# A change to a kernel

A Trainium2 kernel in Tile. Each change is traced through the code before it is run; then its result is given, and at the end why.

## The inputs

From the reference program:

~~~python
D_MODEL = 1024
BATCH = 1
SEQ = 512
DEPTH = 2
N_A = DEPTH // 2
N_B = DEPTH - N_A
HEAD_DIM = 64
MEM_LEN = 256
N_MEM_HEADS = 4
MEM_WIDTH = N_MEM_HEADS * HEAD_DIM
MIX_WIDTH = D_MODEL - MEM_WIDTH
CONV_CH = MIX_WIDTH
CONV_WIDTH = 31
N_FOX_HEADS = MIX_WIDTH // HEAD_DIM
D_FF = 2816
FFN_CONV_WIDTH = 3
BLOCK_Q = 128
RMS_EPS = 1e-6
LN_EPS = 1e-5
GRID_W = 64
CHUNK = 128
Q_BLOCK = 128
D_A = D_MODEL // 2
H_A = 8
HD_A = D_A // H_A
D_B = D_MODEL // 2
H_B = D_B // HEAD_DIM
KV_HEADS = 2
Q_PER_KV = H_B // KV_HEADS
D_KV = KV_HEADS * HEAD_DIM
ROPE_AXIS_DIM = HEAD_DIM // 2
ROPE_THETA = 10000.0
EPS = 1e-6
SPLITS = (D_A, D_A, D_A, D_B, D_KV, D_KV, D_B)
D_IN = sum(SPLITS)
D_MIX = D_A + D_B
_drawn_inputs = setup_inputs
def setup_inputs(seed=0):
    out = dict(first_inputs(seed))
    for name, value in second_inputs(seed + 1).items():
        if name != "x":
            out[name + "_2"] = value
    return out
def setup_inputs(seed=0):
    import zlib
    import numpy as np
    out = dict(_drawn_inputs(seed))
    spreads = {}
    factors = {'ln_b': 2.724, 'g_mem': 6.029, 'ln_a_b_2': 3.948, 'q_norm_g_2': 8.0, 'k_norm_g_2': 8.0}
    for name, (base, spread) in spreads.items():
        noise = np.random.default_rng([zlib.crc32(name.encode()), seed]).standard_normal(out[name].shape)
        drawn = base * np.exp(spread * noise) if base else spread * noise
        out[name] = __import__('jax').numpy.asarray(drawn.astype(out[name].dtype))
    for name, factor in factors.items():
        out[name] = (out[name] * factor).astype(out[name].dtype)
    return out
~~~

## The kernel

This version passes the check below. Parts that the changes do not touch are left out, as marked.

~~~python
from collections import deque
from contextlib import ExitStack
import concourse.bass as bass
import concourse.tile as tile
from concourse import mybir
from concourse._compat import with_exitstack
F32 = mybir.dt.float32
F32R = mybir.dt.float32r
I32 = mybir.dt.int32
AF = mybir.ActivationFunctionType
ALU = mybir.AluOpType
AX = mybir.AxisListType
ENG = mybir.EngineType
S = 512
D = 1024
KD = 8
MEM = 256
DFF = 2816
NP = DFF // 128
CH = 768
TAPS = 31
STEPS = 6
TAP0 = 4 * STEPS
NT = TAPS - TAP0
VW = S + 32
VAW = 256 + 12
RMS_EPS = 1e-6
LN_EPS = 1e-5
GROUPS = [list(range(0, 6)), list(range(6, 12)), list(range(12, 17)), list(range(17, 22))]
def ffn_steps():
    steps, todo = [], []
    for g, pairs in enumerate(GROUPS):
        for n, i in enumerate(pairs):
            steps.append(("pair", i))
            if n >= 1:
                steps += todo[:3]
                todo = todo[3:]
        steps += todo
        todo = [("down", g, m) for m in range(8)]
    return steps + todo
def weight_plan():
    plan = []
    def add(*names, cols=1024):
        plan.extend((n, cols) for n in names)
    for i in range(3):
        add(f"ga.{i}", f"gg.{i}")
    add("mk0.0", "mk0.1", "mv0.0", "mv0.1", "qm0.0", "qm0.1")
    for i in range(3, 6):
        add(f"ga.{i}", f"gg.{i}")
    add(*[f"cd.{i}" for i in range(6)], cols=128 * STEPS)
    add("mk1.0", "mk1.1", "mv1.0", "mv1.1")
    for l in range(2):
        if l == 1:
            add("qm1.0", "qm1.1")
            add(*[f"q.{t}" for t in range(6)])
            add("va.0", "va.1", cols=3 * VAW)
            add("va.2", cols=2 * VAW)
            add("vb.0", "vb.1")
            add(*[f"k.{t}" for t in range(6)])
            add("vc.0", "vc.1")
        add(*[f"o{l}.{m}" for m in range(8)])
        for st in ffn_steps():
            if st[0] == "pair":
                add(f"ug{l}.{st[1]}", f"uv{l}.{st[1]}")
            else:
                add(f"dn{l}.{st[1]}.{st[2]}", cols=128 * len(GROUPS[st[1]]))
    for l in range(2):
        add(f"bk{l}")
        add(*[f"bq{l}.{t}" for t in range(4)])
        add(*[f"bw{l}.{c}" for c in range(4)])
# ... lines 71 to 74 left out
    offs, at = {}, 0
# ... lines 76 to 79 left out
PLAN, OFFS, WTOTAL = weight_plan()
ORDER = [n for n, _ in PLAN]
PCOLS = [
    ("g_mix", 16), ("b_glu", 12), ("w_dw_a", 6 * NT), ("b_dw_a", 6), ("ln_g", 6), ("ln_b", 6),
    ("g_kv", 8), ("b_f", 1), ("fq", 3), ("fk", 3), ("g_mem", 8), ("g_ffn", 16), ("w_dw_f", 2 * 44 * 3), ("b_dw_f", 88),
    ("g_final", 8), ("pre_g", 16), ("post_g", 16), ("qn", 2), ("kn", 2), ("onehot", 12), ("sel", 2),
    ("lng2", 8), ("lnb2", 8),
# ... lines 87 to 91 left out
PTOTAL = _at
OPB = 34
YB = 16
FOXS = (3,)
WRAW = 3
WLO = 3
WHI = 4
THB = 4
GF = 2
WARM = 16
VB = 3
TAIL = (4, 6, 4)
@with_exitstack
def two_blocks_kernel(ctx: ExitStack, tc: tile.TileContext, xT, memT, wflat, params, ident_d, mask_d,
                      rope, sbrow, pgrow, out):
    nc = tc.nc
    V, A, G, T = nc.vector, nc.scalar, nc.gpsimd, nc.tensor
    gp = ctx.enter_context(tc.tile_pool(name="gp", bufs=1))
    pp = ctx.enter_context(tc.tile_pool(name="pp", bufs=1, space=bass.MemoryType.PSUM))
    def op(dt=F32R, n="op"):
        return gp.tile([128, 512], dt, tag="op", name=n, bufs=OPB)
    def ps(tag, bufs):
        return pp.tile([128, 512], F32, tag=tag, name=tag, bufs=bufs)
    def ps_mm():
        return ps("mm", 4)
    def ps_s():
        return ps("s", 2)
    def ps_t():
        return ps("t", 2)
    def small(shape, n, bufs=4):
        return gp.tile(shape, F32, tag=n, name=n, bufs=bufs)
    prm = gp.tile([128, PTOTAL], F32, name="prm")
    gmix = gp.tile([128, 16], F32, name="gmix")
    ident = gp.tile([128, 128], F32, name="ident")
    identr = gp.tile([128, 128], F32R, name="identr")
    maskr = gp.tile([128, 128], F32R, name="maskr")
    mraw = op(F32, "mraw")[:, :128]
    ones = gp.tile([128, 128], F32, name="ones")
    onesr = gp.tile([128, 128], F32R, name="onesr")
    gfp = gp.tile([128, 8], F32, name="gfp")
    qg8 = gp.tile([128, 2], F32, name="qg8")
    x = [gp.tile([128, S], F32, name=f"x{k}") for k in range(KD)]
    def P(name, i=0, w=1):
        if name == "g_mix":
            return gmix[:, i:i + w]
        o = POFF[name][0] + i
        return prm[:, o:o + w]
    def tt(o, a, b, f):
        V.tensor_tensor(out=o, in0=a, in1=b, op=f)
    def stt(o, a, s, b, f0, f1):
        V.scalar_tensor_tensor(out=o, in0=a, scalar=s, in1=b, op0=f0, op1=f1)
    def ts(o, a, s1, f0, s2=None, f1=None):
        if f1 is None:
            V.tensor_scalar(out=o, in0=a, scalar1=s1, scalar2=None, op0=f0)
        else:
            V.tensor_scalar(out=o, in0=a, scalar1=s1, scalar2=s2, op0=f0, op1=f1)
    def act(o, a, f, **k):
        A.activation(out=o, in_=a, func=f, **k)
    def f32(ap):
        return ap.bitcast(F32)
    def mm(o, l, r, start, stop):
        T.matmul(out=o, lhsT=l, rhs=r, start=start, stop=stop)
    def mm3(o, lh, ll, rh, rl, start, stop):
        mm(o, lh, rh, start, False)
        mm(o, lh, rl, False, False)
        mm(o, ll, rh, False, stop)
    clock = [0]
    delayed = []
    back = deque()
    def later(n, fn):
        delayed.append((clock[0] + n, fn))
    def tick():
        clock[0] += 1
        while delayed and min(d[0] for d in delayed) <= clock[0]:
            i = min(range(len(delayed)), key=lambda j: delayed[j][0])
            delayed.pop(i)[1]()
        if back:
            back.popleft()()
    def flush():
        while delayed:
            i = min(range(len(delayed)), key=lambda j: delayed[j][0])
            delayed.pop(i)[1]()
    def drain():
        while back or delayed:
            tick()
    def run(gen, n=None):
        for _ in gen:
            tick()
            if n is not None:
                n -= 1
                if n == 0:
                    return False
        return True
    def chain(gens):
        for g in gens:
            yield from g
    def split(src, hi, lo, n=0):
        A.copy(hi, src)
        if n:
            later(n, lambda: tt(lo, src, f32(hi), ALU.subtract))
        else:
            tt(lo, src, f32(hi), ALU.subtract)
    def split_scaled(src, s, hi, lo, n=0):
        act(hi, src, AF.Copy, scale=s)
        if n:
            later(n, lambda: stt(lo, src, s, f32(hi), ALU.mult, ALU.subtract))
        else:
            stt(lo, src, s, f32(hi), ALU.mult, ALU.subtract)
    wat = {"dma": 0, "split": 0}
    raws, parts = {}, {}
    def wdma_to(i):
        while wat["dma"] <= min(i, len(ORDER) - 1):
            n = wat["dma"]
            off, c = OFFS[ORDER[n]]
            raws[n] = gp.tile([128, 1024], F32, tag="wraw", name="wraw", bufs=WRAW)
            nc.sync.dma_start(out=raws[n][:, :c], in_=wflat[off:off + 128 * c].rearrange("(p c) -> p c", p=128))
            wat["dma"] += 1
    def wsplit_to(i):
        while wat["split"] <= min(i, len(ORDER) - 1):
            n = wat["split"]
            wdma_to(n)
            if ORDER[n][:2] in ("cd", "ws"):
                return
            c = OFFS[ORDER[n]][1]
            raw = raws.pop(n)
            hi = gp.tile([128, 1024], F32R, tag="whi", name="whi", bufs=WHI)
            lo = gp.tile([128, 1024], F32R, tag="wlo", name="wlo", bufs=WLO)
            split(raw[:, :c], hi[:, :c], lo[:, :c])
            parts[n] = hi, lo
            wat["split"] += 1
            wdma_to(n + 2)
    def raw_weights(name):
        i = ORDER.index(name)
        assert wat["split"] == i
        wdma_to(i + 2)
        wat["split"] += 1
        return raws.pop(i)
    def weights(name):
        i = ORDER.index(name)
        wsplit_to(i)
        return i, parts.pop(i)
    def mt(name, ops, evac, ks=None):
        i, (hi, lo) = weights(name)
        o = ps_mm()
        n = len(ops)
        w = ops[0][0].shape[-1]
        for e, k in enumerate(ks or range(n)):
            c = slice(k * 128, (k + 1) * 128)
            mm3(o[:, :w], hi[:, c], lo[:, c], ops[k][0], ops[k][1], e == 0, e == n - 1)
            if e == 1:
                wsplit_to(i + 2)
            yield
        evac(o)
    def mts(names, ops, evacs):
        ws = []
        for n in names:
            i, w = weights(n)
            ws.append(w)
        os = [ps_mm() for _ in names]
        for k in range(KD):
            c = slice(k * 128, (k + 1) * 128)
            for (hi, lo), o in zip(ws, os):
                mm3(o, hi[:, c], lo[:, c], ops[k][0], ops[k][1], k == 0, k == KD - 1)
            yield
        wsplit_to(i + 2)
        for e, o in zip(evacs, os):
            e(o)
    def token_major(names, ops, width, per, evac):
        nb = ops[0][0].shape[-1] // 128
        os = [ps_mm() for _ in range(nb)]
        for c, n in enumerate(names):
            i, (hi, lo) = weights(n)
            for kk in range(min(per, KD - c * per)):
                k = c * per + kk
                w = slice(kk * width, (kk + 1) * width)
                for t in range(nb):
                    b = slice(t * 128, (t + 1) * 128)
                    mm3(os[t][:, :width], ops[k][0][:, b], ops[k][1][:, b], hi[:, w], lo[:, w],
                        k == 0, k == KD - 1)
                    if kk == 0 and t == 1:
                        wsplit_to(i + 2)
                    yield
        for t in range(nb):
            evac(t, os[t])
    def token_blocks(names, ops, width, per, evac):
        ws = []
        for n in names:
            i, w = weights(n)
            ws.append(w)
        for t in range(ops[0][0].shape[-1] // 128):
            o = ps_mm()
            b = slice(t * 128, (t + 1) * 128)
            for k in range(KD):
                hi, lo = ws[k // per]
                w = slice(k % per * width, (k % per + 1) * width)
                mm3(o[:, :width], ops[k][0][:, b], ops[k][1][:, b], hi[:, w], lo[:, w], k == 0, k == KD - 1)
                if k % 2:
                    yield
            if t == 2:
                wsplit_to(i + 1)
            evac(t, o)
    def colsum(srcs, rhs, w=1):
        nb = srcs[0].shape[-1] // 128
        o = ps_t()
        ov = o[:, :nb * len(srcs) * w].rearrange("p (b s w) -> p b s w", b=nb, w=w)
        for s, src in enumerate(srcs):
            for b in range(nb):
                mm(ov[:, b, s, :], src[:, b * 128:(b + 1) * 128], rhs, True, True)
        return ov
    def rsqrt(o, v):
        n = v.shape[-1]
        i = gp.tile([128, 40], I32, tag="rsi", name="rsi", bufs=1)[:, :n]
        t = gp.tile([128, 40], F32, tag="rst", name="rst", bufs=1)[:, :n]
        ts(i, v.bitcast(I32), 1, ALU.logical_shift_right)
        ts(o.bitcast(I32), i, -1.0, ALU.mult, float(0x5F3759DF), ALU.add)
        for _ in range(3):
            tt(t, o, o, ALU.mult)
            stt(t, t, -0.5, v, ALU.mult, ALU.mult)
            stt(o, t, 1.5, o, ALU.add, ALU.mult)
    def spread_a(r, w=128):
        nb = r.shape[1]
        R = gp.tile([128, 4, 128], F32, tag="spread", name="spread", bufs=1)
        V.tensor_copy(R[:, :nb, :].rearrange("p b (g w) -> p b g w", w=w),
                      r.unsqueeze(3).to_broadcast([128, nb, 128 // w, w]))
        return R, nb
    def spread_b(Rn, dst):
        R, nb = Rn
        o = ps_t()
        for b in range(nb):
            T.transpose(out=o[:, b * 128:(b + 1) * 128], in_=R[:, b, :], identity=ident)
        A.copy(dst, o[:, :nb * 128])
    def rb_tile():
        return gp.tile([128, S], F32, tag="rb", name="rb", bufs=1)
    class Sq:
        def __init__(self, n=S, tag="ss"):
            self.ss = gp.tile([128, n], F32, tag=tag, name=tag, bufs=1)
            self.n = n
            self.first = True
        def add(self, src, n=0, **k):
            if self.first:
                act(self.ss, src, AF.Square, **k)
                self.first = False
                return
            q = gp.tile([128, S], F32, tag="sq", name="sq", bufs=2)[:, :self.n]
            act(q, src, AF.Square, **k)
            if n:
                later(n, lambda: tt(self.ss, self.ss, q, ALU.add))
            else:
                tt(self.ss, self.ss, q, ALU.add)
    class Norm:
        def __init__(self, sq, d=D, eps=RMS_EPS):
            self.sq, self.d, self.eps = sq, d, eps
        def a(self):
            c = colsum([self.sq.ss], ones[:, 0:1])[:, :, 0, 0]
            n = c.shape[-1]
            v = small([128, 4], "var")
            self.r = small([128, 4], "rs4")
            ts(v[:, :n], c, 1.0 / self.d, ALU.mult, self.eps, ALU.add)
            rsqrt(self.r[:, :n], v[:, :n])
            self.R = spread_a(self.r[:, :n].unsqueeze(2))
        def b(self, dst=None):
            self.rb = rb_tile() if dst is None else dst
            spread_b(self.R, self.rb)
    def feed(k, gname, gi, sq=None, h=None, n=0):
        h = h or (op(), op())
        split_scaled(x[k], P(gname, gi + k), h[0], h[1], n)
        if sq is not None:
            sq.add(x[k], n)
        return h
    def residual(hs, sq, gname, gi):
        def done(m, o):
            tt(x[m], x[m], o, ALU.add)
            hs.append(feed(m, gname, gi, sq, None, 1))
        return done
    HALVES = ((slice(0, 64), slice(64, 128)), (slice(64, 128), slice(0, 64)))
    def stack_hi(src, tiles, dup):
        for hh, (r, o) in enumerate(HALVES):
            t = tiles[2 * hh] if dup else tiles[hh]
            A.copy(t[r], src[r])
            if dup:
                A.copy(t[o], src[r])
    def stack_lo(src, tiles, dup):
        for hh, (r, o) in enumerate(HALVES):
            if dup:
                h, l = tiles[2 * hh], tiles[2 * hh + 1]
                tt(l[r], src[r], f32(h[r]), ALU.subtract)
                A.copy(l[o], f32(l[r]))
            else:
                t = tiles[hh]
                tt(t[o], src[r], f32(t[r]), ALU.subtract)
    class Pair:
        def __init__(self, wp, nks, value, mask, sink):
            self.wp, self.nks, self.value, self.mask, self.sink = wp, nks, value, mask, sink
            self.nj = nks[-1] // 128
            self.scale = None
        def begin(self):
            self.sums = small([128, 8], "sums", 3)
            self.p = [[None] * 4 for _ in range(2)]
            self.t, self.turned = [None] * 2, [None] * 2
        def scores(self, hh, i):
            nk = self.nks[i]
            self.s = ps_s()
            q = slice(i * 128, (i + 1) * 128)
            terms = self.terms[hh]
            for a, (st, mv) in enumerate(terms):
                mm(self.s[:, :nk], st[:, q], mv[:, :nk], a == 0, a == len(terms) - 1 and not self.mask)
            if self.mask:
                mm(self.s[:, nk - 128:nk], identr, maskr, False, True)
        def maxima(self, hh, i):
            self.nm = small([128, 1], "nmx")
            V.reduce_max(out=self.nm, in_=self.s[:, :self.nks[i]], axis=AX.X, negate=True)
            if self.scale:
                tt(self.nm, self.nm, self.scale(hh, i), ALU.mult)
        def exps(self, hh, i):
            nk = self.nks[i]
            p = self.wp.tile([128, nk], F32, tag=f"p{i}", name=f"p{i}", bufs=3)
            self.p[hh][i] = p
            c = 4 * hh + i
            act(p, self.s[:, :nk], AF.Exp, bias=self.nm, scale=self.scale(hh, i) if self.scale else 1.0,
                accum_out=self.sums[:, c:c + 1])
        def first(self, j):
            return next(i for i, nk in enumerate(self.nks) if nk > j * 128)
        def turn(self, hh, j):
            i0 = self.first(j)
            self.t[hh] = ps_t()
            for i in range(i0, 4):
                T.transpose(out=self.t[hh][:, (i - i0) * 128:(i - i0 + 1) * 128],
                            in_=self.p[hh][i][:, j * 128:(j + 1) * 128], identity=ident)
        def turn_out(self, hh, j):
            w = (4 - self.first(j)) * 128
            th = self.wp.tile([128, S], F32, tag="th", name="th", bufs=THB)[:, :w]
            if hh == 0:
                A.copy(th, self.t[hh][:, :w])
            else:
                V.tensor_copy(th, self.t[hh][:, :w])
            self.turned[hh] = th
        def product(self, j):
            if j == 0:
                self.o = ps_mm()
            v = self.value(j)
            i0 = self.first(j) * 128
            for hh, (r, _) in enumerate(HALVES):
                mm(self.o[r, i0:], v[:, r], self.turned[hh], j == 0, j == self.nj - 1)
        def sums_a(self):
            ri = small([128, 8], "rinv", 2)
            V.reciprocal(out=ri, in_=self.sums)
            self.R = spread_a(ri.rearrange("p (h b) -> p b h", h=2), 64)
        def sums_b(self):
            self.rb = self.wp.tile([128, S], F32, tag="arb", name="arb", bufs=1)
            spread_b(self.R, self.rb)
        def finish(self):
            on = self.wp.tile([128, S], F32, tag="on", name="on", bufs=1)
            tt(on, self.o, self.rb, ALU.mult)
            self.sink(on)
    def attention(pairs, fill):
        for n in range(len(pairs) + 1):
# ... lines 448 to 451 left out
            for g in range(8):
# ... lines 453 to 475 left out
                if b and g == b.nj:
                    b.finish()
    def mem_attention(wp, qs, ks, vs, outs, qd_tile):
        pairs = []
        for t in range(2):
            def value(j, t=t):
                c = slice(j * 256 + t * 128, j * 256 + (t + 1) * 128)
                return vs[:, c]
            def sink(on, t=t):
                outs[t] = (op(), op())
                split(on, outs[t][0], outs[t][1], 1)
            p = Pair(wp, [256] * 4, value, False, sink)
            def prep(p=p, t=t):
                qd = [qd_tile() for _ in range(4)]
                stack_hi(qs[t], qd, True)
                stack_lo(qs[t], qd, True)
                p.terms = [[(qd[2 * hh + a], ks[t][:, hh * 256:(hh + 1) * 256]) for a in range(2)]
                           for hh in range(2)]
# ... lines 494 to 497 left out
    wp0 = ln0.enter_context(tc.tile_pool(name="l0", bufs=1, reuse_waits="tile"))
    dp = ln0.enter_context(tc.tile_pool(name="dram", bufs=1, space=bass.MemoryType.DRAM))
    part = ExitStack()
    wp = part.enter_context(tc.tile_pool(name="l0a", bufs=1, reuse_waits="tile"))
# ... lines 502 to 518 left out
    sq = Sq()
# ... lines 520 to 522 left out
    mem_ops = []
    mrb = wp0.tile([128, MEM], F32, name="mrb")
    def mem_feed(c):
        hi, lo = op(), op()
        for a in range(2):
            cs = slice(a * MEM, (a + 1) * MEM)
            m_sq.add(mem_raw[c][:, cs])
            split_scaled(mem_raw[c][:, cs], P("g_mem", 2 * c + a), hi[:, cs], lo[:, cs])
            mem_ops.append((hi[:, cs], lo[:, cs]))
# ... lines 532 to 535 left out
    def load(i):
        raws4[i] = wp0.tile([128, 4, VW - 4], F32, tag="vr", name="vr", bufs=3)
        for r in range(4):
            nc.gpsimd.dma_start(out=raws4[i][32 * r:32 * r + 32, :, :],
                                in_=parked[i].rearrange("(g c) n -> c g n", g=4)[:, :, r:r + VW - 4])
    def conv(i):
        w = raw_weights(f"cd.{i}")
        o = ps_mm()
        for t in range(STEPS):
            for g in range(4):
                c = (t * 4 + g) * 32
                mm(o[32 * g:32 * g + 32, :], w[:, c:c + 32], raws4[i][:, g, 4 * t:4 * t + S],
                   t == 0, t == STEPS - 1)
            yield
        tt(vc[i], o, vc[i], ALU.add)
        if i == 0:
            back.extend([centre_c, centre_a, centre_b, lambda: centred(0)])
            back.extend([lambda j=j: centred(j) for j in range(1, 6)])
        elif i < 5:
            back.append(lambda: moments(i))
    def last_taps(i, v):
        y = op(F32, "vc")
        vc.append(y)
        def tap(n):
            src, w = v[:, TAP0 + n:TAP0 + n + S], P("w_dw_a", i * NT + n)
            if n == 0:
                act(y, src, AF.Identity, scale=w, bias=P("b_dw_a", i))
            else:
                stt(y, src, w, y, ALU.mult, ALU.add)
        back.extend([lambda n=n: tap(n) for n in range(NT)])
    centre = {}
    vq = Sq()
    def centre_c():
        centre["c"] = colsum([vc[0]], ones[:, 0:1])[:, :, 0, 0]
    def centre_a():
        mu = small([128, 4], "mu")
        ts(mu, centre["c"], 1.0 / 128, ALU.mult)
        centre["R"] = spread_a(mu.unsqueeze(2))
    def centre_b():
        centre["b"] = op(F32, "mub")
        spread_b(centre["R"], centre["b"])
    def centred(i):
        tt(vc[i], vc[i], centre["b"], ALU.subtract)
        if i == 0:
            moments(0)
    def moments(i):
        vq.add(vc[i])
        if i:
            tt(vs, vs if i > 1 else vc[0], vc[i], ALU.add)
    def gated(i, oa, og):
        v = wp0.tile([128, VW], F32, tag="v", name="v", bufs=VB)
        V.memset(v[:, :30], 0.0)
        V.memset(v[:, S + 30:], 0.0)
        g = wp0.tile([128, S], F32, tag="gg", name="gg", bufs=1)
        tt(g, og, norm.rb, ALU.mult)
        act(g, g, AF.Sigmoid, bias=P("b_glu", 6 + i))
        tt(v[:, 30:S + 30], oa, norm.rb, ALU.mult)
        stt(v[:, 30:S + 30], v[:, 30:S + 30], P("b_glu", i), g, ALU.add, ALU.mult)
        d = dp.tile([128, VW], F32, tag="vd", name="vd", bufs=6)
# ... lines 595 to 600 left out
    with tc.manual_schedule():
        warm = op(F32, "warm").bitcast(mybir.dt.bfloat16)[:, :S]
        V.memset(warm, 0.0)
        A.copy(small([128, 1], "ov"), warm[:, :1])
        o = ps_t()
        for _ in range(WARM):
            mm(o, warm[:, :128], warm, True, True)
        h.append(feed(0, "g_mix", 0))
        wsplit_to(0)
        for k in range(1, 3):
            h.append(feed(k, "g_mix", 0))
        wsplit_to(1)
        ws = [weights(n)[1] for n in ("ga.0", "gg.0")]
        order = [(0, 0), (0, 1), (1, 0), (0, 2), (1, 1)]
        for k in range(3, KD):
            order += [(0, k), (1, k - 1)]
        done = 0
        for m, k in order + [(1, KD - 1)]:
            c = slice(k * 128, (k + 1) * 128)
            mm3(hold[m], ws[m][0][:, c], ws[m][1][:, c], h[k][0], h[k][1], k == 0, k == KD - 1)
            if (m, k) in ((0, 6), (0, 7)):
                wsplit_to(k - 4)
            if m == 0:
                if k + 3 < KD:
                    h.append(feed(k + 3, "g_mix", 0))
                if k > 2:
                    for _ in range(2):
                        if done < KD:
                            sq.add(x[done])
                            done += 1
        V.memset(ones, 1.0)
        A.copy(identr, ident)
        A.copy(maskr, mraw)
        A.copy(onesr, ones)
        tt(gfp, P("g_final", 0, 8), P("pre_g", 0, 8), ALU.mult)
        ts(qg8, P("qn", 0, 2), 0.125, ALU.mult)
        wsplit_to(3)
    pause = [lambda: None] * 5
    back.extend(pause[:4])
    back.append(norm.a)
    back.extend(pause)
    back.append(norm.b)
    back.append(lambda: gated(0, *hold))
    back.extend([lambda c=c: mem_feed(c) for c in range(4)])
    back.extend(pause + pause[:3])
    back.append(m_norm.a)
    back.extend(pause)
    back.append(lambda: m_norm.b(mrb))
    def gate(i):
        pair = []
        yield from mt(f"ga.{i}", h, pair.append)
        yield from mt(f"gg.{i}", h, pair.append)
        gated(i, *pair)
    with tc.manual_schedule():
# ... lines 655 to 658 left out
    def mem_key(l):
        def evac(o):
            kf = wp0.tile([128, MEM], F32, tag="mkf", name="mkf", bufs=2)
            tt(kf, o[:, :MEM], mrb, ALU.mult)
            kt = op()
            memk[l].append(kt)
            t = [kt[:, :MEM], kt[:, MEM:]]
            stack_hi(kf, t, False)
            later(1, lambda: stack_lo(kf, t, False))
        return evac
    def mem_value(l):
        def evac(t, o):
            cs = slice(t * 256, (t + 1) * 256)
            act(memv[l][:, cs], o[:, :256], AF.Copy, scale=m_norm.r[:, t:t + 1])
        return token_major([f"mv{l}.{c}" for c in range(2)], mem_ops, 256, 4, evac)
    def queries(to, alloc, nm):
        def evac(o):
            q = alloc()
            stt(q, o, 0.125, nm.rb, ALU.mult, ALU.mult)
            to.append(q)
        return evac
    qs = []
    to_q = queries(qs, lambda: wp0.tile([128, S], F32, tag="qm", name="qm", bufs=2), norm)
    for t in range(2):
        run(mt(f"mk0.{t}", mem_ops, mem_key(0)))
    run(mem_value(0))
    for t in range(2):
        run(mt(f"qm0.{t}", h, to_q))
    memo = [None, None]
    pairs = mem_attention(wp, qs, memk[0], memv[0], memo, lambda: op(n="qd"))
    pairs[0].prep()
    gates = chain([gate(i) for i in range(3, 6)])
    def fill(n, s):
        if n == 0 and s == 4:
            pairs[1].prep()
        run(gates, GF)
    attention(pairs, fill)
    run(gates)
    with tc.manual_schedule():
        for i in range(6):
            if 1 <= i < 4:
                load(i + 2)
            if i == 5:
                drain()
                first = ORDER.index("mk1.0")
                back.extend([lambda: None] + [lambda n=n: wsplit_to(first + n) for n in range(3)])
            run(conv(i))
        mem1 = chain([mt(f"mk1.{t}", mem_ops, mem_key(1)) for t in range(2)] + [mem_value(1)])
        moments(5)
        run(mem1, 8)
        c = colsum([vs, vq.ss], ones[:, 0:1])[:, :, :, 0]
        dm, var, r = (small([128, 4], n) for n in ("mu", "var", "rs4"))
        ts(dm, c[:, :, 0], 1.0 / CH, ALU.mult)
        ts(var, c[:, :, 1], 1.0 / CH, ALU.mult)
        R = spread_a(dm.unsqueeze(2))
        m2 = small([128, 4], "m2", 1)
        tt(m2, dm, dm, ALU.mult)
        tt(var, var, m2, ALU.subtract)
        ts(var, var, 0.0, ALU.max, LN_EPS, ALU.add)
        rsqrt(r, var)
        run(mem1, TAIL[0])
        dmb = op(F32, "dmb")
        spread_b(R, dmb)
        R = spread_a(r.unsqueeze(2))
        run(mem1, TAIL[1])
        lnb = rb_tile()
        spread_b(R, lnb)
        mixed = list(memo)
        def normed(i):
            tt(vc[i], vc[i], dmb, ALU.subtract)
            stt(vc[i], vc[i], P("ln_g", i), lnb, ALU.mult, ALU.mult)
            act(vc[i], vc[i], AF.Silu, bias=P("ln_b", i))
            hl = op(), op()
            A.copy(hl[0], vc[i])
            mixed.append(hl)
        def normed_lo(i):
            hl = mixed[2 + i]
            tt(hl[1], vc[i], f32(hl[0]), ALU.subtract)
        normed(0)
        run(mem1, TAIL[2])
        normed(1)
        normed_lo(0)
        run(mem1)
        flush()
        hs, sq = [], Sq()
        done = residual(hs, sq, "g_ffn", 0)
        gen = mts([f"o0.{m}" for m in range(3)], mixed, [lambda o, m=m: done(m, o) for m in range(3)])
        run(gen, 2)
        for i in range(6):
            if i < 4:
                normed(i + 2)
            if i < 5:
                normed_lo(i + 1)
            run(gen, 1)
    run(gen)
    part.close()
    ln0.close()
    def ffn(l, h, sq, done):
        with tc.tile_pool(name=f"ffn{l}", bufs=1, reuse_waits="tile") as wp:
            norm = Norm(sq)
            ops = {}
            ys = {}
            def half(i, hf, o):
                wn = ("ug", "uv")[hf]
                w = POFF["w_dw_f"][0] + (l * 44 + hf * NP + i) * 3
                u = wp.tile([128, S], F32, tag=wn, name=wn, bufs=2)
                y = wp.tile([128, S], F32, tag="y" + wn, name="y" + wn, bufs=2)
                tt(u, o, norm.rb, ALU.mult)
                act(y, u, AF.Copy, scale=prm[:, w + 2:w + 3])
                ys[i, hf] = y
                def taps():
                    stt(y[:, 1:], u[:, :S - 1], prm[:, w + 1:w + 2], y[:, 1:], ALU.mult, ALU.add)
                    stt(y[:, 2:], u[:, :S - 2], prm[:, w:w + 1], y[:, 2:], ALU.mult, ALU.add)
                    if hf == 0:
                        act(y, y, AF.Silu, bias=P("b_dw_f", l * 44 + i))
                        return
                    stt(y, y, P("b_dw_f", l * 44 + NP + i), ys[i, 0], ALU.add, ALU.mult)
                    ops[i] = [wp.tile([128, S], F32R, tag="yop", name="yop", bufs=YB) for _ in range(2)]
                    split(y, ops[i][0], ops[i][1], 1)
                later(2, taps)
            for step in ffn_steps():
                if step[0] == "down":
                    g, m = step[1:]
                    last = g == len(GROUPS) - 1
                    if last and m == 0:
                        flush()
                    run(mt(f"dn{l}.{g}.{m}", [ops[i] for i in GROUPS[g]],
                           lambda o: done(m, o) if last else tt(x[m], x[m], o, ALU.add)))
                    continue
                i = step[1]
                gate = mt(f"ug{l}.{i}", h, lambda o: half(i, 0, o))
                val = mt(f"uv{l}.{i}", h, lambda o: half(i, 1, o))
                if i == 0:
                    hold = []
                    run(mt(f"ug{l}.{i}", h, hold.append))
                    flush()
                    norm.a()
                    run(val, 4)
                    norm.b()
                    half(i, 0, hold[0])
                else:
                    run(gate)
                run(val)
    for m in range(3, 8):
        run(mt(f"o0.{m}", mixed, lambda o: done(m, o)))
    h, sq1 = [], Sq()
    ffn(0, hs, sq, residual(h, sq1, "g_mix", 8))
    with tc.tile_pool(name="l1", bufs=1, reuse_waits="tile") as wp:
        norm = Norm(sq1)
        qs, hold = [], []
        to_q = queries(qs, lambda: wp.tile([128, S], F32, tag="qm", name="qm", bufs=2), norm)
        run(mt("qm1.0", h, hold.append))
        flush()
        norm.a()
        gen = mt("qm1.1", h, to_q)
        run(gen, 5)
        norm.b()
        to_q(hold[0])
        run(gen)
        Q = []
        to_Q = queries(Q, lambda: op(F32, "qf"), norm)
        def last_query():
            for k, _ in enumerate(mt("q.5", h, to_Q)):
                feed(k, "g_kv", 0, None, h[k], 1)
                yield
        qgen = chain([mt(f"q.{t}", h, to_Q) for t in range(5)] + [last_query()])
        def qd_tile():
            return wp.tile([128, S], F32R, tag="qd", name="qd", bufs=6)
        memo = [None, None]
        pairs = mem_attention(wp, qs, memk[1], memv[1], memo, qd_tile)
        pairs[0].prep()
        def fill(n, s):
            if n == 0 and s == 4:
                pairs[1].prep()
            run(qgen, 2)
        attention(pairs, fill)
        run(qgen)
        flush()
        y = wp.tile([128, S], F32, tag="th", name="fy", bufs=THB)
        e = wp.tile([128, S], F32, tag="th", name="fe", bufs=THB)
        u = wp.tile([128, S], F32, tag="th", name="fu", bufs=THB)
        cum = wp.tile([128, S], F32, tag="th", name="fc", bufs=THB)
        ch = wp.tile([128, S], F32R, tag="p3", name="ch", bufs=3)
        st = wp.tile([128, S], F32, name="st")
        kx = [wp.tile([128, S], F32R, name=f"kx{i}") for i in range(4)]
        fr = gp.tile([128, 4, 128], F32, tag="spread", name="spread", bufs=1)
        V.memset(fr, 0.0)
        def gates():
            o = ps_t()
            for b in range(4):
                T.transpose(out=o[:, b * 128:(b + 1) * 128], in_=fr[:, b, :], identity=ident)
            ts(y, o, P("b_f"), ALU.add)
            stt(e, y, -1.0, y, ALU.mult, ALU.min)
            act(e, e, AF.Exp)
        def logs():
            ts(u, e, 1.0, ALU.add)
            stt(e, u, -1.0, e, ALU.add, ALU.subtract)
            act(u, u, AF.Ln)
        def sums():
            tt(u, u, e, ALU.subtract)
            stt(y, y, 0.0, u, ALU.min, ALU.subtract)
            V.memset(e, 1.0)
            V.tensor_tensor_scan(out=cum, data0=e, data1=y, initial=0.0, op0=ALU.mult, op1=ALU.add)
            A.copy(ch, cum)
            tt(cum, cum, f32(ch), ALU.subtract)
        def rows():
            for n, o in (("fq", st), ("fk", y)):
                ts(o, f32(ch), P(n, 1), ALU.mult, P(n, 0), ALU.add)
                stt(o, cum, P(n, 2), o, ALU.mult, ALU.add)
            for i, t in enumerate(kx):
                r = HALVES[i % 2][1]
                A.copy(t[r], y[r])
        val = [[None] * 2 for _ in range(3)]
        def value(c):
            def evac(t, o):
                if t % 2 == 0:
                    val[c][t // 2] = op(F32, "val")
                cs = slice((t % 2) * 256, (t % 2) * 256 + 256)
                act(val[c][t // 2][:, cs], o[:, :256], AF.Copy, scale=norm.r[:, t:t + 1])
                if c == 0:
                    ts(fr[:, t, :].rearrange("p (g w) -> p g w", w=16)[:, :, :12],
                       o[:, 256:VAW].unsqueeze(1).to_broadcast([128, 8, 12]), norm.r[:, t:t + 1], ALU.mult)
            return evac
        run(token_major([f"va.{c}" for c in range(3)], h, VAW, 3, value(0)))
        later(2, gates)
        later(6, logs)
        later(10, sums)
        later(14, rows)
        run(token_major([f"vb.{c}" for c in range(2)], h, 256, 4, value(1)))
        K = []
        def key(o):
            kf = wp.tile([128, S], F32, tag="qm", name="kf", bufs=2)
            tt(kf, o, norm.rb, ALU.mult)
            K.append(kf)
        run(mt("k.0", h, key))
        run(mt("k.1", h, key))
        kgen = chain([mt(f"k.{t}", h, key) for t in range(2, 6)]
                     + [token_blocks([f"vc.{c}" for c in range(2)], h, 256, 4, value(2))])
        mixed = memo
        def fox(p):
            def value(j):
                c = (j % 2) * 256 + (p % 2) * 128
                return val[p // 2][j // 2][:, c:c + 128]
            def sink(on):
                mixed.append((op(), op()))
                split(on, *mixed[-1], 1)
            pair = Pair(wp, [128, 256, 384, 512], value, True, sink)
            def prep():
                ks = [wp.tile([128, S], F32R, tag="ks", name="ks", bufs=4) for _ in range(2)]
# ... lines 908 to 932 left out
        hs, sq = [], Sq()
        done = residual(hs, sq, "g_ffn", 8)
        outk = []
        ogen = mts(["o1.0", "o1.1"], mixed, [lambda o, m=m: done(m, o) for m in range(2)])
        def fill(n, s):
            p = n + 1
            if s == 0 and p < 6:
                nexts[p] = pairs[p].prep()
            if run(kgen, 2 if s in FOXS and n < 5 else 1):
                if n >= 5 and len(outk) < 6:
                    outk.append(next(ogen))
                tick()
            if p in nexts:
                next(nexts[p], None)
# ... lines 947 to 952 left out
    def final(m, o):
        tt(x[m], x[m], o, ALU.add)
        hl = (op(), op())
        split_scaled(x[m], gfp[:, m:m + 1], hl[0], hl[1], 1)
        sq1.add(x[m], 1)
        sq2.add(x[m], 2, scale=P("g_final", m))
        h.append(hl)
    ffn(1, hs, sq, final)
    class NormTwo:
# ... lines 962 to 977 left out
        def b(self):
            self.rb = rb_tile()
            spread_b(self.R, self.rb)
            self.R = spread_a(self.rf.unsqueeze(2))
        def c(self):
            self.rbf = wp.tile([128, S], F32, name="rbf")
            spread_b(self.R, self.rbf)
    for l in range(2):
        with tc.tile_pool(name=f"b{l}", bufs=1, reuse_waits="tile") as wp:
            def work(tag, bufs=1, dt=F32):
                return wp.tile([128, S], dt, tag=tag, name=tag, bufs=bufs)
            cos, sin = work("cos"), work("sin")
            sbt = wp.tile([128, 4, 128], F32, name="sbt")
# ... lines 991 to 998 left out
                def s0():
                    d["sw"] = work("sw", 2)
                    V.stream_shuffle(out=d["sw"], in_=qg, mask=[(j + 16) % 32 for j in range(32)])
                def s1():
                    tt(qg, qg, cos, ALU.mult)
                    tt(d["sw"], d["sw"], sin, ALU.mult)
                def s2():
                    tt(qg, qg, d["sw"], ALU.add)
                    d["t"] = [op() for _ in range(4 if dup else 2)]
                    dst.append(d["t"])
                    stack_hi(qg, d["t"], dup)
                def s3():
                    stack_lo(qg, d["t"], dup)
                return [s0, s1, s2, s3]
            def squares(o):
                q = op(F32, "rsq")
                act(q, o, AF.Square)
                sqs.append(q)
            def key(o):
                raw = op(F32, "raw")
                act(raw, o, AF.Copy, scale=P("kn", l))
                squares(o)
                kraw.append(raw)
            def query(o):
                raw = op(F32, "raw")
                act(raw, o, AF.Copy, scale=qg8[:, l:l + 1])
                squares(o)
                back.extend(turned(raw, Qs, False))
# ... lines 1027 to 1051 left out
            def head_norms():
                c = colsum(sqs, P("sel", 0, 2), 2)
                r2 = small([128, 4], "r2", 1)
                tt(r2, norm.r, norm.r, ALU.mult)
                ts(fac, c.rearrange("p b s w -> p b (s w)"), 1.0 / 64, ALU.mult)
                tt(fac, fac, r2.unsqueeze(2).to_broadcast([128, 4, 10]), ALU.mult)
                ts(fac, fac, RMS_EPS, ALU.add)
                rsqrt(fr.rearrange("p b s -> p (b s)"), fac.rearrange("p b s -> p (b s)"))
                tt(fac, fr, norm.r.unsqueeze(2).to_broadcast([128, 4, 10]), ALU.mult)
            def key_scale():
                R = spread_a(fac[:, :, 0:2], 64)
                f = work("sw", 2)
                def s1():
                    spread_b(R, f)
                def s2():
                    tt(kraw[0], kraw[0], f, ALU.mult)
                return [s1, s2] + turned(kraw[0], kd, True)
# ... lines 1069 to 1072 left out
            def gate_value(t, o):
                v = wp.tile([128, S], F32, tag=f"p{t}", name="va", bufs=3)
                va.append(v)
                act(v, o, AF.Copy, scale=norm.r[:, t:t + 1])
                def stats():
                    bs = small([128, 6], "bs")
                    V.bn_stats(out=bs, in_=v)
                    V.bn_aggr(out=mv4[:, t, :], in_=bs)
                back.append(stats)
            def gate_scale():
                ts(rv4, mv4[:, :, 1], RMS_EPS, ALU.add)
                rsqrt(rs4, rv4)
            def gate_norm(t):
                ts(va[t], va[t], mv4[:, t, 0:1], ALU.subtract, rs4[:, t:t + 1], ALU.mult)
# ... lines 1087 to 1094 left out
            def attn_value(o):
                vt = work("vt")
                tt(vt, o, norm.rb, ALU.mult)
                def turn():
                    o = ps_t()
                    for b in range(4):
                        T.transpose(out=o[:, b * 128:(b + 1) * 128], in_=vt[:, b * 128:(b + 1) * 128], identity=ident)
                    vv.append(op(F32, "vv"))
                    A.copy(vv[0], o)
                later(2, turn)
            run(mt(f"bv{l}", h, attn_value))
            gb = []
            def gate_b(o):
                g = op(F32, "gate")
                tt(g, o, norm.rb, ALU.mult)
                act(g, g, AF.Silu)
                gb.append(g)
# ... lines 1112 to 1144 left out
            def gate_u(t):
                def evac(o):
                    u = work("u")
                    tt(u, o, norm.rb, ALU.mult)
                    tt(z[t], z[t], u, ALU.mult)
                return evac
            def gate_a(t):
                def evac(o):
                    g = work(f"g{t}") if t > 1 else work(("cos", "sin")[t])
                    tt(g, o, norm.rb, ALU.mult)
                    ga.append(g)
                return evac
            def finish_a(t):
                act(ga[t], ga[t], AF.Silu)
                tt(z[t], z[t], ga[t], ALU.mult)
                ya[t] = (op(), op())
                split(z[t], ya[t][0], ya[t][1], 1)
            pairs = []
            for t in range(4):
                def value(j):
                    cs = slice(j * 128, (j + 1) * 128)
                    return vv[0][:, cs]
                def sink(on, t=t):
                    tt(on, on, gb[t], ALU.mult)
                    yb[t] = (op(), op())
                    split(on, yb[t][0], yb[t][1], 1)
# ... lines 1171 to 1179 left out
            def fill(n, s):
                if run(jobs, 2):
                    tick()
                if n == 4 and s < 4:
                    if s == 0:
                        run(jobs)
                    finish_a(s)
# ... lines 1187 to 1190 left out
            if l == 0:
                sq, sq1 = Sq(), Sq()
                og, h = [], []
                def out_tile(m):
                    def evac(o):
                        g = op(F32, "og")
                        sq.add(o, 1)
                        act(g, o, AF.Copy, scale=P("post_g", m))
                        og.append(g)
                    return evac
# ... lines 1201 to 1206 left out
                def update(k):
                    tt(og[k], og[k], post.rb, ALU.mult)
                    tt(x[k], x[k], og[k], ALU.add)
                    h.append((op(), op()))
                    act(h[k][0], x[k], AF.Copy, scale=P("pre_g", 8 + k))
                def update_lo(k):
                    stt(h[k][1], x[k], P("pre_g", 8 + k), f32(h[k][0]), ALU.mult, ALU.subtract)
                    sq1.add(x[k])
# ... lines 1215 to 1228 left out
            def out_half(hf, t, o):
                c = 2 * t + hf
                j = gp.tile([128, S], F32, tag="sq", name="sq", bufs=2)
                act(j, o, AF.Square, accum_out=osq[:, c:c + 1])
                og[t][hf] = op(F32, "og")
                tt(og[t][hf], o, pg[hf], ALU.mult)
            def out_rows(t):
                v, r = small([128, 1], "ov"), small([128, 1], "or")
                tt(v, osq[:, 2 * t:2 * t + 1], osq[:, 2 * t + 1:2 * t + 2], ALU.add)
                ts(v, v, 1.0 / D, ALU.mult, RMS_EPS, ALU.add)
                rsqrt(r, v)
                for hf in range(2):
                    g = og[t][hf]
                    stt(g, g, r, xt[2 * t + hf], ALU.mult, ALU.add)
                    nc.sync.dma_start(out=out[t * 128:(t + 1) * 128, hf * 512:(hf + 1) * 512], in_=g)
# ... lines 1244 to 1266 left out
def _layout(inputs):
    import numpy as np
    a = {k: np.asarray(v) for k, v in inputs.items()}
    def ktile(w):
        k, m = w.shape
        return w.reshape(k // 128, 128, m).transpose(1, 0, 2).reshape(128, -1)
# ... lines 1273 to 1340 left out
    def cols(v):
        return v.reshape(-1, 128).T
# ... lines 1343 to 1349 left out
    p["b_f"] = np.tile(np.concatenate([a["b_f"], np.zeros(4, f)]), 8)[:, None]
    p["fq"] = np.tile(np.repeat(np.array([[1, 0, 0], [1, 0, 0], [0, 1, 0], [0, 0, 1]], f), 16, axis=0), (2, 1))
    p["fk"] = np.tile(np.repeat(np.array([[0, -1, 0], [0, 0, -1], [1, 0, 0], [1, 0, 0]], f), 16, axis=0), (2, 1))
# ... lines 1353 to 1375 left out
def kernel(**inputs):
# ... lines 1377 to 1383 left out
    for name, v in _layout(inputs).items():
        v = _np.ascontiguousarray(v)
        arrays[f"in_{name}_dram"] = v
        args.append(nc.dram_tensor(f"in_{name}_dram", v.shape, _mybir.dt.from_np(v.dtype), kind="ExternalInput").ap())
    args.append(nc.dram_tensor("out_0_dram", (S, D), _mybir.dt.float32, kind="ExternalOutput").ap())
# ... lines 1389 to 1393 left out
~~~

## The check

Each version is built for the chip and then run in the instruction-level simulator with its race detector on. The run must end, and the outputs must be finite and agree with the reference within bounds. A version can fail by a data race, a semaphore race, a deadlock, NaN or inf, wrong values, a read of memory that it has not written, or a refusal by the build. The simulator fills memory that was never written with NaN and refuses most reads of bytes that still belong to an earlier tile. Tile gives a tile its slot at its first write; tiles of one tag take their slots in the order in which the code first writes them, while other ready work may be reordered; a deadlock over slots is found when the kernel is built. The race detector takes semaphore waits and drains, with what follows from them, as order. Queue order serves between TensorE's matmuls and transposes, except in the row-tile case below; on another engine it does not order a compute instruction's write after an earlier compute instruction's read, whatever the distance. It also counts as data races, when nothing orders them, two engines on one PSUM bank and 32-partition quadrant, reads included; two matmuls from different row tiles of one tiling mode into one bank and quadrant; and two Pool instructions in which different Q7 cores both read or both write the same 16 partitions, the cores being counted from each operand's start partition. A wait on an engine's compute instruction covers its earlier compute instructions. Most reads of SBUF or PSUM bytes last written under another tensor's name are refused, padding included.

## Change 1, to the kernel above

~~~diff
--- before.py
+++ after.py
@@ -48,7 +48,7 @@
     for i in range(3, 6):
         add(f"ga.{i}", f"gg.{i}")
     add(*[f"cd.{i}" for i in range(6)], cols=128 * STEPS)
-    add("mk1.0", "mk1.1", "mv1.0", "mv1.1")
+    add("mk1.0", "mk1.1", "o0.0", "o0.1", "mv1.0", "mv1.1")
     for l in range(2):
         if l == 1:
             add("qm1.0", "qm1.1")
@@ -58,7 +58,7 @@
             add("vb.0", "vb.1")
             add(*[f"k.{t}" for t in range(6)])
             add("vc.0", "vc.1")
-        add(*[f"o{l}.{m}" for m in range(8)])
+        add(*[f"o{l}.{m}" for m in range(0 if l else 2, 8)])
         for st in ffn_steps():
             if st[0] == "pair":
                 add(f"ug{l}.{st[1]}", f"uv{l}.{st[1]}")
@@ -100,7 +100,7 @@
 GF = 2
 WARM = 16
 VB = 3
-TAIL = (4, 6, 4)
+TAIL = (4, 1, 3)
 @with_exitstack
 def two_blocks_kernel(ctx: ExitStack, tc: tile.TileContext, xT, memT, wflat, params, ident_d, mask_d,
                       rope, sbrow, pgrow, out):
@@ -701,11 +701,12 @@
             if i == 5:
                 drain()
                 first = ORDER.index("mk1.0")
-                back.extend([lambda: None] + [lambda n=n: wsplit_to(first + n) for n in range(3)])
+                back.extend([lambda: wsplit_to(first), lambda: wsplit_to(first + 1)])
+                act(small([128, 1], "ov"), ones[:, :1], AF.Silu)
             run(conv(i))
-        mem1 = chain([mt(f"mk1.{t}", mem_ops, mem_key(1)) for t in range(2)] + [mem_value(1)])
         moments(5)
-        run(mem1, 8)
+        gen = chain([mt(f"mk1.{t}", mem_ops, mem_key(1)) for t in range(2)])
+        run(gen, 8)
         c = colsum([vs, vq.ss], ones[:, 0:1])[:, :, :, 0]
         dm, var, r = (small([128, 4], n) for n in ("mu", "var", "rs4"))
         ts(dm, c[:, :, 0], 1.0 / CH, ALU.mult)
@@ -716,14 +717,18 @@
         tt(var, var, m2, ALU.subtract)
         ts(var, var, 0.0, ALU.max, LN_EPS, ALU.add)
         rsqrt(r, var)
-        run(mem1, TAIL[0])
+        run(gen, TAIL[0])
         dmb = op(F32, "dmb")
         spread_b(R, dmb)
         R = spread_a(r.unsqueeze(2))
-        run(mem1, TAIL[1])
+        run(gen)
+        mixed = list(memo)
+        hs, sq = [], Sq()
+        done = residual(hs, sq, "g_ffn", 0)
+        gen = mts(["o0.0", "o0.1"], mixed, [lambda o, m=m: done(m, o) for m in range(2)])
+        run(gen, TAIL[1])
         lnb = rb_tile()
         spread_b(R, lnb)
-        mixed = list(memo)
         def normed(i):
             tt(vc[i], vc[i], dmb, ALU.subtract)
             stt(vc[i], vc[i], P("ln_g", i), lnb, ALU.mult, ALU.mult)
@@ -735,21 +740,15 @@
             hl = mixed[2 + i]
             tt(hl[1], vc[i], f32(hl[0]), ALU.subtract)
         normed(0)
-        run(mem1, TAIL[2])
-        normed(1)
-        normed_lo(0)
+        run(gen, 2 - TAIL[1])
+        mem1 = mem_value(1)
+        for i in range(6):
+            if i < 5:
+                normed(i + 1)
+            normed_lo(i)
+            run(mem1, TAIL[2])
+            run(gen, 1)
         run(mem1)
-        flush()
-        hs, sq = [], Sq()
-        done = residual(hs, sq, "g_ffn", 0)
-        gen = mts([f"o0.{m}" for m in range(3)], mixed, [lambda o, m=m: done(m, o) for m in range(3)])
-        run(gen, 2)
-        for i in range(6):
-            if i < 4:
-                normed(i + 2)
-            if i < 5:
-                normed_lo(i + 1)
-            run(gen, 1)
     run(gen)
     part.close()
     ln0.close()
~~~

### Trace

1. Hunks in order.
 - Plan: o0.0 and o0.1 move between mk1.1 and mv1.0; the later list starts at o0.2 for layer 0.
 - TAIL becomes (4, 1, 3).
 - Conv tail: `back` gets two `wsplit_to` calls instead of a pause and three; a Silu `act` on an "ov" small is added.
 - mem1 is replaced by `gen` for the two mk1 tiles; mem_value(1) moves later.
 - After `run(gen)`, `mixed`, `hs`, `sq`, `done` and an `mts(["o0.0", "o0.1"])` generator are made; TAIL[1]=1 step runs before `spread_b`.
 - The final loop interleaves normed, normed_lo, 3 steps of mem1 and 1 step of gen. Tags touched include wraw, whi (4), wlo (3), mm (4 banks), op, ss, rb.

2. The "ov" activation. It reads `ones[:, :1]`, written by `V.memset(ones, 1.0)` in the first manual block, and writes a fresh [128, 1] F32 tile in SBUF. The operand is legal for ScalarE, and nobody reads the result. The tag has bufs=4 and its earlier user is the warm-up copy. Closed.

3. Does the plan agree with the order of consumption? `weights` calls `wsplit_to(i)`, which splits everything up to i in plan order and keeps it in `parts`. The calls go mk1.0, mk1.1, o0.0, o0.1, mv1.0, mv1.1. That matches the plan. At i == 5, `first` is mk1.0, and the back queue splits mk1.0 and mk1.1 during conv(5). If a cd block is still next, `wsplit_to` returns early, and `raw_weights("cd.5")` has moved the split counter past it once conv(5) starts. Its first tick comes after that. Closed.

4. PSUM banks of tag "mm". The mts generator takes `os = [ps_mm() for _ in names]`, 2 banks, held through k = 7. token_major takes `nb` = 256 // 128 = 2 more. That is 4 of 4, with no other ps_mm in the loop; the mk1 outputs are evacuated at the end of their `mt`. Spreads use the "t" tag. Closed.

5. Operands of mts. It reads `ops[k]` only at step k. Step 0 and step 1 use memo[0] and memo[1], which exist. In loop trip i, `normed_lo(i)` completes mixed[2 + i] before `run(gen, 1)` runs k = 2 + i: trip 0 reads mixed[2], trip 3 mixed[5], trip 5 mixed[7]. The list is shared, so appends by `normed` are seen. Closed.

6. Weight slots, lo tiles, with `WLO = 3`. Are at most three live at any split?
 - mk1.0 at e == 1: `wsplit_to(i + 2)` splits up to o0.0. Live lo: mk1.0, mk1.1, o0.0 = 3.
 - mk1.1 at e == 1: splits o0.1. mk1.0's last matmul is already written. Live: mk1.1, o0.0, o0.1 = 3.
 - mts starts: both weights are popped, nothing is split. Its next `wsplit_to(i + 2)` stands after the k loop, so it does not run early.
 - mem1 step 1 (c = 0, kk = 0, t = 0): `weights("mv1.0")` splits mv1.0. mk1.1 is finished by `run(gen)`, so its slot is free. Live: o0.0, o0.1, mv1.0 = 3.
 - mem1 step 2 (kk = 0, t = 1): `if kk == 0 and t == 1: wsplit_to(i + 2)` splits mv1.1 and o0.2. The lo of mv1.1 is a fourth tile.

7. Which instruction frees a lo slot for mv1.1? o0.0 and o0.1 are read by mts until k = 7, in trip 5. mv1.0 is read until kk = 3, t = 1, the eighth mem1 step; at three steps a trip, steps 1-3 are in trip 0, 4-6 in trip 1, 7-9 in trip 2. So the earliest release is in trip 2, but the write is in trip 0.

8. Can the engines get there? The lo write is `tt(lo, src, f32(hi), ALU.subtract)` on VectorE, written in trip 0 after normed(1) and normed_lo(0). Behind it on VectorE stand the subtractions of normed(2) and normed_lo(1) of trip 1. On TensorE, gen's k = 3 at the end of trip 1 reads mixed[3], whose lo half comes from normed_lo(1), and it precedes mem1 step 8. So VectorE waits for TensorE's step 8, TensorE waits at k = 3 for normed_lo(1), and that sits behind the blocked VectorE instruction. In the written order nothing overtakes it.

9. Could reordering rescue it? The code sits inside `with tc.manual_schedule():`, where the written order is the evident intent; the loop and its mem1 and gen steps are all indented under it. In that order the slot request comes before any instruction that could release it. Before the change the same helpers never asked for a fourth lo: the three-name mts held exactly three and split ahead only after its k loop. The hi tiles repeat the problem: o0.0, o0.1, mv1.0, mv1.1 fill WHI = 4, and o0.2 is a fifth.

10. Raw tiles: wraw has 3 slots, and each of the mk, o and mv tiles is released by its split; `wdma_to(n + 2)` gives n+1 and n+2 in flight. No separate problem before the block in step 6.

11. Is o0.2 ever multiplied? mts now covers o0.0 and o0.1, while the unchanged line reads `for m in range(3, 8): run(mt(f"o0.{m}", mixed, ...))`. No printed line consumes o0.2. Then x[2] lacks its residual, `hs` has 7 entries instead of 8, and `mt` in the layer-0 ffn uses n = 7 with activations from x[3] paired with weight chunk 2. Finite but wrong values would follow on every schedule that runs.

12. Sq: the new `sq` shares tag "ss" with `vq`; its first write occurs in `feed` after mts ends, and the colsum reading `vq.ss` is written earlier. Closed. The omitted attention and gated lines do not bear on these points.

13. Weighing: two faults are found. The fourth lo tile is asked for while three are held by later matmuls, a cycle over slots that the build meets first. The dropped o0.2 gives wrong values only if the kernel gets to run. The forecast is a deadlock, with wrong values as the fallback if the builder can reorder this block.

Verdict before the run: it deadlocks (chance of passing: 2 in 100).

### Result

The version deadlocked.

~~~text
DeadlockException: Deadlock detected!
Tile whi_1660 (needed by I-1662, InstTensorCopy from kernel.py::189) is waiting for a slot of tag 'whi' (without tag= or offset=, a tile's tag is its name) of pool 'gp' (bufs=4); all of that tag's slots are held by whi_1494, whi_1565, whi_1642, whi_1654.
Tile wlo_1655 (needed by I-1657, InstTensorTensor from kernel.py::140) is waiting for a slot of tag 'wlo' (without tag= or offset=, a tile's tag is its name) of pool 'gp' (bufs=3); all of that tag's slots are held by wlo_1495, wlo_1566, wlo_1643.
Tile wraw_1664 (needed by I-1665, InstDMACopy from kernel.py::207) is waiting for a slot of tag 'wraw' (without tag= or offset=, a tile's tag is its name) of pool 'gp' (bufs=3); all of that tag's slots are held by wraw_1569, wraw_1646, wraw_1658.
If the tiles on a line above must be live at the same time, raise bufs= for their tag or give some of them another tag.
  line 1388, in kernel: with _tile.TileContext(nc) as tc:
~~~

## Trying a fix

Steps 6 to 9: wlo_1655 is mv1.1's lo, blocked by wlo_1495, wlo_1566 and wlo_1643 (o0.0, o0.1, mv1.0); whi_1660 is o0.2's hi, a fifth. mem_value(1) must not split ahead; a lookahead argument spares other callers and needs no space. Step 11's dropped o0.2 is restored.

~~~diff
--- before.py
+++ after.py
@@ -257,5 +257,5 @@
         for e, o in zip(evacs, os):
             e(o)
-    def token_major(names, ops, width, per, evac):
+    def token_major(names, ops, width, per, evac, ahead=2):
         nb = ops[0][0].shape[-1] // 128
         os = [ps_mm() for _ in range(nb)]
@@ -270,5 +270,5 @@
                         k == 0, k == KD - 1)
                     if kk == 0 and t == 1:
-                        wsplit_to(i + 2)
+                        wsplit_to(i + ahead)
                     yield
         for t in range(nb):
@@ -671,5 +671,5 @@
             cs = slice(t * 256, (t + 1) * 256)
             act(memv[l][:, cs], o[:, :256], AF.Copy, scale=m_norm.r[:, t:t + 1])
-        return token_major([f"mv{l}.{c}" for c in range(2)], mem_ops, 256, 4, evac)
+        return token_major([f"mv{l}.{c}" for c in range(2)], mem_ops, 256, 4, evac, 0 if l else 2)
     def queries(to, alloc, nm):
         def evac(o):
@@ -799,5 +799,5 @@
                     run(gate)
                 run(val)
-    for m in range(3, 8):
+    for m in range(2, 8):
         run(mt(f"o0.{m}", mixed, lambda o: done(m, o)))
     h, sq1 = [], Sq()
~~~

mv1.1 is now split at mem1's ninth step, in trip 2, after mv1.0's last matmul: three lo and four hi tiles are live. o0.2 is split only after the loop, and range(2, 8) multiplies it, so `hs` gets eight entries. The new risk is the `op` tag, since `mem_ops` stays live through the loop; the printed users stay under 34, but left-out lines may hold more. Chance of passing: 88 in 100.

The patched version passed the check.

The run confirms that the patched version builds without the cycle and that its outputs agree; it was not run on a chip. The patch cures the fault for the check. It gives up the early split of mv1.1, o0.2 and o0.3 in layer 1's `mem_value`, while raw loads still run ahead. "must not split ahead" is too strong: more slots, given space, would also serve. The count of four live hi tiles is too high: when mv1.1 is split, mv1.0's last matmul is already written, so the hi tiles still needed are those of o0.0, o0.1 and mv1.1, three like the lo tiles. The `range(2, 8)` hunk was not tested alone.

## Why change 1 failed

The deciding rule comes from the message: a tile waits while all slots of its tag are held. A slot must therefore be released by instructions that do not depend on the write waiting for it. Before the change `run(mem1)` finished before the `mts` for layer 0 began, so `token_major` split o0.0 and o0.1 ahead with at most three lo tiles live, its own weights included, and those weights were released by matmuls that needed no later split.

On a chip. The build stops while the instructions are being ordered, so no program exists and nothing reaches a chip.

The trace in hindsight. The forecast was right, by the right cause. Steps 6 to 8 decided it, and step 9's fifth hi tile is in the message as well.

The result settles step 9's doubt whether reordering could rescue the block: the build found the cycle. Step 10 cleared `wraw` only before the block; the message lists it as a third wait, which follows from the blocked splits.

Step 11's second fault follows from the code, but no run showed it alone, since the build stopped first. The patched version does not have it: it loops over `range(2, 8)`.

To carry over. When a generator that prefetches weights is interleaved with one that holds its own weights to the end, count the tiles of each tag live at every look-ahead split, and check that the instructions that release a slot do not depend on the request that needs it. A release written before the request is the plain way to see to that.
